# Three-block transformer: convolution and differential attention, gated spatial mixing, sliding-window attention

A Trainium2 kernel in Tile, and a series of changes to it. Each change is traced through the code, then its result is given.

Most activations are kept feature-major in up to 81 `ring` tiles of [128, 512], and every weight piece goes from a `raw` tile into a high part and a low part so that `mm3` can form each product from three matmuls. The generators for attention, convolution, normalisation and residuals are interleaved with the main matmul stream by `Flow`, a clock kept at build time that decides where each instruction is written in the code. Accumulators take the 8 PSUM banks, ScalarE and VectorE evacuate them, GpSimd does some SBUF additions and powers, and DMAs load weights ahead of use. `tc.manual_schedule()` keeps the written order, and Tile derives all semaphores and slot waits from the accesses. Pieces named in `KEPT` are split into `ring` tiles, because both token halves read them.

## The inputs

The reference program's inputs, by name, type and shape:

~~~text
x: float32 [1, 512, 1024]
p: float32 [1, 1, 512, 256]
pre_norm_gain: float32 [1, 1024]
w_in: float32 [1, 1024, 4096]
lambda_q1: float32 [1, 64]
lambda_k1: float32 [1, 64]
lambda_q2: float32 [1, 64]
lambda_k2: float32 [1, 64]
subln_gain: float32 [1, 128]
conv_w: float32 [1, 3, 512]
w_out: float32 [1, 1024, 1024]
post_norm_gain: float32 [1, 1024]
w_ple_proj: float32 [1, 256, 1024]
ple_norm_gain: float32 [1, 1024]
w_ple_gate: float32 [1, 1024, 1024]
a_w_in_2: float32 [1, 1024, 6144]
a_ln_g_2: float32 [1, 2048]
a_ln_b_2: float32 [1, 2048]
a_w_s_2: float32 [1, 8, 128, 128]
a_b_s_2: float32 [1, 8, 128]
a_w_out_2: float32 [1, 2048, 1024]
a_pre_g_2: float32 [1, 1024]
a_post_g_2: float32 [1, 1024]
kv_norm_g_2: float32 [1024]
w_k_2: float32 [1024, 256]
w_v_2: float32 [1024, 256]
b_w_in_2: float32 [1, 1024, 2048]
b_sinks_2: float32 [1, 16]
b_w_out_2: float32 [1, 1024, 1024]
b_pre_g_2: float32 [1, 1024]
b_post_g_2: float32 [1, 1024]
~~~

## The kernel

This version passes the check below.

~~~python
import heapq
import math
from contextlib import ExitStack
import concourse.bass as bass
import concourse.tile as tile
from concourse import mybir
from concourse.masks import make_identity
from concourse._compat import with_exitstack
F32 = mybir.dt.float32
F32R = mybir.dt.float32r
AF = mybir.ActivationFunctionType
ALU = mybir.AluOpType
AX = mybir.AxisListType
PSUM = bass.MemoryType.PSUM
P = 128
T = 512
NT = T // P
KD = 8
EPS = 1e-6
SUBLN_EPS = 1e-5
NEG = -1e30
RING = 81
WRAW = 3
WHL = 3
AHEAD_RAW = 5
AHEAD_HL = 2
LAG_S = 2
F_HALF = 7
POOL_NORM = True
POOL_RES = (1, 2, 3, 4, 5, 6, 7)
HB_WAIT = 1000
POOL_ST6 = True
POOL_TAIL = (0, 2, 4)
PACE_A, PACE_B, PACE_LN = 5000, 5500, 8000
WARM = 8
V_PRE, V_POST, V_PLE, V_APRE, V_APOST, V_KV, V_BPRE, V_BPOST = (8 * i for i in range(8))
V_LNG, V_LNB = 64, 80
V_SUB = 96
V_CONV = 97
NVEC = 109
H_NSL, H_ISL, H_QSC = 0, 16, 32
NCST = 40
HALF = (slice(0, 256), slice(256, 512))
SLOPE_A = [2.0 ** (-8 * (h + 1) / 4) for h in range(4)]
SLOPE_B = [2.0 ** (-8.0 * (h + 1) / 16) for h in range(16)]
R_SINK = 0
R_LAM = 16
NROW = 16 + 256
KEPT = [("a_w_out", i) for i in range(8 + 2 * (F_HALF - 4), 16)] + [("w_kv", i) for i in range(4)]
SEQ = (
    [("w_in", i) for i in (0, 1, 2, 3, 4, 5, 8, 9, 10, 11, 6, 7, 12, 13, 14, 15)]
    + [("w_in", 16 + 4 * part + h) for h in range(4) for part in range(4)]
    + [("w_out", i) for i in range(8)]
    + [("w_ple", i) for i in range(2)]
    + [("w_gate", i) for i in range(8)]
    + [("a_w_in", i) for i in range(16)]
    + [("a_w_in", 16 + 16 * z + f) for f in range(16) for z in range(2)]
    + [("a_w_out", i) for i in range(16)]
    + [("w_kv", i) for i in range(4)]
    + [("b_w_in", i) for i in range(16)]
    + [("b_w_out", i) for i in (0, 1, 2, 3, 4, 5, 6, 7, 8, 9, 10, 11, 4, 5, 6, 7)]
)
class Flow:
    LAT = 130.0
    def __init__(self):
        self.eng = dict(pe=0.0, dve=0.0, act=0.0, pool=0.0, dma=0.0)
        self.ready = {}
        self.heap, self.conds = [], []
        self.seq = 0
    @property
    def t(self):
        return self.eng["pe"]
    def at(self, aps):
        return max((self.ready.get(a.tensor.name, 0.0) + self.LAT for a in aps), default=0.0)
    def op(self, engine, cost, out, ins, after=0.0):
        end = max(self.eng[engine], self.at(ins), after) + cost
        self.eng[engine] = end
        for o in out:
            self.ready[o.tensor.name] = end
    def spawn(self, gen):
        self.seq += 1
        self._step(gen, self.seq)
    def _step(self, gen, seq):
        try:
            w = next(gen)
        except StopIteration:
            return
        if callable(w):
            self.conds.append((w, seq, gen))
        else:
            at = self.t + w if isinstance(w, (int, float)) else self.at(w)
            heapq.heappush(self.heap, (at, seq, gen))
    def _poll(self):
        again = True
        while again:
            again = False
            for c in list(self.conds):
                if c[0]():
                    self.conds.remove(c)
                    self._step(c[2], c[1])
                    again = True
    def tick(self):
        while self.heap and self.heap[0][0] <= self.t:
            _, seq, gen = heapq.heappop(self.heap)
            self._step(gen, seq)
        self._poll()
    def until(self, cond):
        self._poll()
        while not cond():
            at, seq, gen = heapq.heappop(self.heap)
            self.eng["pe"] = max(self.t, at)
            self._step(gen, seq)
            self._poll()
    def drain(self):
        self.until(lambda: not self.heap and not self.conds)
@with_exitstack
def block(ctx: ExitStack, tc: tile.TileContext, xT, pT, w_in, w_out, w_ple, w_gate, a_w_in, a_w_out,
          w_kv, b_w_in, b_w_out, vecs, rows, bs_rows, csts, w_sT, tri, tabA, tabB, out):
    nc = tc.nc
    drams = dict(w_in=w_in, w_out=w_out, w_ple=w_ple, w_gate=w_gate, a_w_in=a_w_in, a_w_out=a_w_out,
                 w_kv=w_kv, b_w_in=b_w_in, b_w_out=b_w_out)
    const = ctx.enter_context(tc.tile_pool(name="const", bufs=1))
    ring = ctx.enter_context(tc.tile_pool(name="ring", bufs=RING))
    wraw = ctx.enter_context(tc.tile_pool(name="wraw", bufs=WRAW))
    whl = ctx.enter_context(tc.tile_pool(name="whl", bufs=WHL))
    small = ctx.enter_context(tc.tile_pool(name="small", bufs=6))
    psum = ctx.enter_context(tc.tile_pool(name="psum", bufs=8, space=PSUM))
    F = Flow()
    uid = [0]
    def nm(s):
        uid[0] += 1
        return f"{s}_{uid[0]}"
    def rt(name, dt=F32):
        return ring.tile([P, T], dt, tag="r", name=nm(name))
    def rt2(name):
        return rt(name + "h", F32R), rt(name + "l", F32R)
    def pst(name):
        return psum.tile([P, T], F32, tag="ps", name=nm(name))
    def sm(name, n):
        return small.tile([P, n], F32, tag=f"s{n}", name=nm(name))
    def size(a):
        return math.prod(a.shape[1:])
    def is_ap(*args):
        return [a for a in args if not isinstance(a, (int, float, type(None)))]
    def act(o, a, func, bias=0.0, scale=1.0, accum_out=None, after=0.0):
        nc.scalar.activation(o, a, func, bias=bias, scale=scale, accum_out=accum_out)
        ex = is_ap(bias, scale, accum_out)
        F.op("act", 80 + 0.84 * size(o) + 93 * len(ex), [o] + is_ap(accum_out), [a] + is_ap(bias, scale), after)
    def stt(o, a, sc, b, op0, op1):
        nc.vector.scalar_tensor_tensor(o, a, sc, b, op0, op1)
        F.op("dve", 70 + 1.04 * size(o) + 65 * len(is_ap(sc)), [o], [a, b] + is_ap(sc))
    def tt(o, a, b, op, after=0.0):
        nc.vector.tensor_tensor(o, a, b, op)
        F.op("dve", 70 + 1.04 * size(o), [o], [a, b], after)
    def ptt(o, a, b, op):
        nc.gpsimd.tensor_tensor(o, a, b, op)
        F.op("pool", 700 if op == ALU.pow else 100 + 2.4 * size(o), [o], [a, b])
    def ts(o, a, s0, s1, op0, op1=None):
        if op1 is None:
            nc.vector.tensor_scalar(o, a, s0, None, op0)
        else:
            nc.vector.tensor_scalar(o, a, s0, s1, op0, op1)
        F.op("dve", 70 + 0.8 * size(o), [o], [a] + is_ap(s0, s1))
    def addmax(o, a, b, s0, mx):
        nc.vector.tensor_tensor_reduce(o, a, b, 1.0, s0, ALU.add, ALU.max, mx)
        F.op("dve", 90 + 1.04 * size(o), [o, mx], [a, b] + is_ap(s0))
    def recip(o, a):
        nc.vector.reciprocal(o, a)
        F.op("dve", 70 + 8 * size(o), [o], [a])
    def vcopy(o, a):
        nc.vector.tensor_copy(o, a)
        F.op("dve", 70 + 0.8 * size(o), [o], [a])
    def dma(q, o, a, kb=256):
        q.dma_start(o, a)
        F.eng["dma"] = max(F.eng["dma"], F.t) + kb * 2.9
        F.ready[o.tensor.name] = F.eng["dma"] + 2000
    def mm(o, a, b, start, stop, cost=None):
        nc.tensor.matmul(o, a, b, start=start, stop=stop)
        F.op("pe", cost or max(107.0, 2 + b.shape[-1] / 2.4), [o], [a, b])
    def mm3(o, a, b, first, last):
        (ah, al), (bh, bl) = a, b
        mm(o, ah, bh, first, False)
        mm(o, ah, bl, False, False)
        mm(o, al, bh, False, last)
    def transpose(o, a):
        nc.tensor.transpose(o, a, ident)
        F.op("pe", 114, [o], [a])
    raws, hls, wpos = {}, {}, [0, 0, 0]
    def wsplit(n):
        raw = raws.pop(n)
        t0 = F.t
        if SEQ[n] in KEPT:
            his, los = [[rt("wk", F32R) for _ in range(2)] for _ in range(2)]
        else:
            hi = whl.tile([P, 1024], F32R, tag="hi", name=nm("whi"))
            lo = whl.tile([P, 1024], F32R, tag="lo", name=nm("wlo"))
            his, los = [[w[:, :512], w[:, 512:]] for w in (hi, lo)]
        for c in range(2):
            r = raw[:, c * 512:(c + 1) * 512]
            act(his[c], r, AF.Copy, after=t0)
            yield [his[c]]
            tt(los[c], r, his[c].bitcast(F32), ALU.subtract, after=t0)
        def part(a, n):
            return his[a // 512][:, a % 512:a % 512 + n], los[a // 512][:, a % 512:a % 512 + n]
        hls[n] = part
    def wload(cur):
        while wpos[0] < min(len(SEQ), cur + AHEAD_RAW + 1):
            name, i = SEQ[wpos[0]]
            raw = wraw.tile([P, 1024], F32, tag="raw", name=nm("raw"))
            raws[wpos[0]] = raw
            if wpos[0] < 3:
                for k in range(2):
                    c = slice(k * 512, k * 512 + 512)
                    dma(nc.sync, raw[:, c], drams[name][i][:, c])
                    dma(nc.sync, x[2 * wpos[0] + k], xT[2 * wpos[0] + k])
                if wpos[0] == 2:
                    for k in (6, 7):
                        dma(nc.sync, x[k], xT[k])
            else:
                dma(nc.sync, raw, drams[name][i], 512)
            wpos[0] += 1
    def wfill(cur):
        wload(cur)
        while wpos[1] < min(len(SEQ), cur + AHEAD_HL + 1):
            wpos[1] += 1
            F.spawn(wsplit(wpos[1] - 1))
    def wget(name, i):
        cur = wpos[2]
        assert SEQ[cur] == (name, i), (SEQ[cur], name, i)
        wfill(cur)
        wpos[2] += 1
        need(hls, cur)
        return hls.pop(cur)
    def need(d, *keys):
        F.until(lambda: all(k in d for k in keys))
        return d[keys[0]]
    def hneed(d, k, half):
        if half is None:
            return need(d, k)
        a = need(d, (k, half))
        return [t[:, HALF[half]] for t in a]
    def fm(name, c0, acts, n=KD, half=None, ws=None):
        o = pst(name)
        if half is not None:
            o = o[:, HALF[half]]
        for k in range(n):
            if k % 8 == 0:
                w = ws[k // 8] if ws else wget(name, c0 + k // 8)
            a = hneed(acts, k, half)
            mm3(o, w(k % 8 * P, P), a, k == 0, k == n - 1)
            F.tick()
        return o
    def ko(name, c0, acts, n=KD, half=None):
        os = [pst(name) for _ in range(4)]
        if half is not None:
            os = [o[:, HALF[half]] for o in os]
        for k in range(n):
            if k % 2 == 0:
                w = wget(name, c0 + k // 2)
            a = hneed(acts, k, half)
            for f in range(4):
                mm3(os[f], w(k % 2 * 512 + f * P, P), a, k == 0, k == n - 1)
                F.tick()
        return os
    def tm(name, c0, acts):
        os = [pst(name) for _ in range(NT)]
        for k in range(KD):
            if k % 2 == 0:
                w = wget(name, c0 + k // 2)
            a = need(acts, k)
            for t in range(NT):
                q = slice(t * P, (t + 1) * P)
                mm3(os[t], (a[0][:, q], a[1][:, q]), w(k % 2 * 512, 512), k == 0, k == KD - 1)
                F.tick()
        return os
    def gsplit(src, d, key, name, gain=None, dst=None):
        hi, lo = dst or rt2(name)
        if gain is None:
            act(hi, src, AF.Copy)
        else:
            act(hi, src, AF.Copy, scale=gain)
        yield [hi]
        if gain is None:
            tt(lo, src, hi.bitcast(F32), ALU.subtract)
        else:
            stt(lo, src, gain, hi.bitcast(F32), ALU.mult, ALU.subtract)
        if d is not None:
            d[key] = (hi, lo)
    class Stat:
        def __init__(self, n=KD, split=False, add2=None):
            self.total, self.split = n, split
            self.add2 = add2 or tt
            self.acc, self.n, self.last = [None] * 2, [0] * 2, [None] * 2
        def add(self, src, half=None):
            c, hs = (slice(0, T), (0, 1)) if half is None else (HALF[half], (half,))
            sq = rt("sq")
            act(sq[:, c], src if src.shape[-1] == c.stop - c.start else src[:, c], AF.Square)
            yield [sq]
            n = self.n[hs[0]]
            for h in hs:
                self.n[h] += 1
            if n == 0:
                for h in hs:
                    self.acc[h] = sq
            elif self.split and n == self.total - 1:
                for h in hs:
                    self.last[h] = sq
            else:
                a = self.acc[hs[0]]
                self.add2(a[:, c], a[:, c], sq[:, c], ALU.add)
        def parts(self):
            return [[a for a in (self.acc[h], self.last[h]) if a is not None] for h in range(2)]
    def cols(parts, name, n, eps, half=None):
        ts_ = range(NT) if half is None else (2 * half, 2 * half + 1)
        o = pst("st")
        for t in ts_:
            for i, a in enumerate(parts[t // 2]):
                mm(o[:, t:t + 1], a[:, t * P:(t + 1) * P], ones, i == 0, i == len(parts[t // 2]) - 1, 214)
        var = sm("var", NT)
        c = slice(ts_[0], ts_[-1] + 1)
        ts(var[:, c], o[:, c], 1.0 / n, eps, ALU.mult, ALU.add)
        r = small.tile([P, NT], F32, tag="rstd", name=nm("rstd"), bufs=4)
        ptt(r[:, c], var[:, c], mhalf[:, c], ALU.pow)
        return r
    def bcast(r, half=None):
        o = pst("bc")
        for t in range(NT) if half is None else (2 * half, 2 * half + 1):
            mm(o[:, t * P:(t + 1) * P], r[:, t:t + 1].to_broadcast([P, P]), ident, True, True, 224)
        return o
    def norm(stat, d, name, n=1024, eps=EPS, copy=True, half=None):
        key = name if half is None else (name, half)
        yield lambda: all(stat.n[h] == stat.total for h in ((0, 1) if half is None else (half,)))
        p = stat.parts()
        yield p[0] + p[1] if half is None else p[half]
        r = cols(p, name, n, eps, half)
        d[name + "c" if half is None else (name + "c", half)] = r
        yield [r]
        o = bcast(r, half)
        if copy:
            rb = rt(name + "rb")
            act(rb, o, AF.Copy)
            d[key] = rb
        else:
            d[key] = o
    D = {}
    x = [rt("x") for _ in range(KD)]
    vec = const.tile([P, NVEC], F32, name="vec")
    nc.sync.dma_start(vec, vecs)
    row = const.tile([P, NROW], F32, name="row")
    nc.gpsimd.dma_start(row, rows)
    cst = const.tile([P, NCST], F32, name="cst")
    nc.gpsimd.dma_start(cst, csts)
    tbA = const.tile([P, T], F32, name="tbA")
    nc.gpsimd.dma_start(tbA, tabA)
    tbB = const.tile([P, 256], F32, name="tbB")
    nc.gpsimd.dma_start(tbB, tabB)
    ident = const.tile([P, P], F32, name="ident")
    make_identity(nc, ident)
    ones = const.tile([P, 1], F32, name="ones")
    nc.vector.memset(ones, 1.0)
    onesq = const.tile([P, P], F32, name="onesq")
    nc.vector.memset(onesq, 1.0)
    mhalf = const.tile([P, 16], F32, name="mhalf")
    nc.vector.memset(mhalf, -0.5)
    def v1(base, j):
        return vec[:, base + j:base + j + 1]
    def half_silu2(ps, rb, name, d, key):
        z = rt(name)
        tt(z, ps, rb, ALU.mult)
        th = rt(name + "t")
        act(th, z, AF.Tanh, scale=0.5)
        yield [th]
        o = rt(name + "s")
        stt(o, th, 1.0, z, ALU.add, ALU.mult)
        d[key] = o
    h1 = {}
    wload(0)
    warm = pst("warm")
    for _ in range(WARM):
        nc.tensor.matmul(warm[:, :P], onesq, onesq, start=True, stop=True)
    st = Stat()
    def first_stat(k):
        yield 1500 * k
        yield from st.add(x[k])
    w = None
    for k in range(KD):
        if k < 2 * WHL:
            if k % 2 == 0:
                w = wsplit(k // 2)
                next(w)
                wpos[1] += 1
        hi, lo = rt2("h1")
        act(hi, x[k], AF.Copy, scale=v1(V_PRE, k))
        if k < 2 * WHL:
            next(w, None)
        stt(lo, x[k], v1(V_PRE, k), hi.bitcast(F32), ALU.mult, ALU.subtract)
        h1[k] = hi, lo
    for k in range(KD):
        F.spawn(first_stat(k))
    F.spawn(norm(st, D, "n1"))
    lambda_init = 0.8 - 0.6 * math.exp(-0.3 * 0)
    nlam = const.tile([P, 1], F32, name="nlam")
    gsub = const.tile([P, 1], F32, name="gsub")
    hg = const.tile([P, KD], F32, name="hg")
    def lam():
        yield 20000
        pr = small.tile([P, 64], F32, tag="lampr", name="lampr", bufs=1)
        ls = sm("ls", 2)
        for i in range(2):
            c = R_LAM + 128 * i
            tt(pr, row[:, c:c + 64], row[:, c + 64:c + 128], ALU.mult)
            nc.vector.tensor_reduce(ls[:, i:i + 1], pr, AX.X, ALU.add)
        le = sm("le", 2)
        act(le, ls, AF.Exp)
        yield [le]
        tt(nlam, le[:, 1:2], le[:, 0:1], ALU.subtract)
        ts(nlam, nlam, lambda_init, None, ALU.subtract)
        ts(gsub, vec[:, V_SUB:V_SUB + 1], 0.5 * (1.0 - lambda_init), None, ALU.mult)
        ts(hg, vec[:, V_PLE:V_PLE + KD], 0.5, None, ALU.mult)
        D["lam"] = True
    F.spawn(lam())
    Q, K, V = {}, {}, {}
    LO, HI = slice(0, 64), slice(64, 128)
    def ev_q(o, scale, rb, d, key):
        yield lambda: rb in D
        f = rt("ev")
        stt(f, o, scale, D[rb], ALU.mult, ALU.mult)
        st = [rt("qs", F32R) for _ in range(2)]
        act(st[0][LO], f[LO], AF.Copy)
        act(st[1][HI], f[HI], AF.Copy)
        yield st
        tt(st[0][HI], f[LO], st[0][LO].bitcast(F32), ALU.subtract)
        tt(st[1][LO], f[HI], st[1][HI].bitcast(F32), ALU.subtract)
        d[key] = st
    def ev_k(o, rb, d, key):
        yield lambda: rb in D
        f = rt("ev")
        tt(f, o, D[rb], ALU.mult)
        got = []
        for a, b in ((LO, HI), (HI, LO)):
            kh = rt("kh", F32R)
            act(kh[a], f[a], AF.Copy)
            vcopy(kh[b], f[a])
            got.append([kh])
        yield [got[0][0], got[1][0]]
        for i, (a, b) in enumerate(((LO, HI), (HI, LO))):
            kl = rt("kl", F32R)
            for c in (a, b):
                tt(kl[c], f[a], got[i][0][a].bitcast(F32), ALU.subtract)
            got[i].append(kl)
        d[key] = got
    def scores(o, q, k):
        mm(o, q, k[0], True, False)
        mm(o, q, k[1], False, True)
    def ev_rows(o, t, d, key):
        f = rt("ev")
        ts(f, o, D["n1c"][:, t:t + 1], None, ALU.mult)
        yield from gsplit(f, d, key, "v")
    A, MIX, SZA, done = {}, {}, {}, [0] * 4
    def attn_unit(h, b):
        kk = (b + 1) * P
        qs = slice(b * P, (b + 1) * P)
        nmx = sm("nmx", 2)
        ssum = sm("ssum", 2)
        es = []
        for m in range(2):
            o = pst("sc")
            scores(o[:, :kk], Q[h][m][:, qs], [a[:, :kk] for a in K[h][m]])
            es.append(o)
        yield es
        for m in range(2):
            o = es[m]
            es[m] = rt("s")
            addmax(es[m][:, :kk], o[:, :kk], tbA[:, T - kk:], -3e38, nmx[:, m:m + 1])
        neg = sm("neg", 2)
        ts(neg, nmx, -SLOPE_A[h], None, ALU.mult)
        for m in range(2):
            act(es[m][:, :kk], es[m][:, :kk], AF.Exp, bias=neg[:, m:m + 1], scale=SLOPE_A[h],
                accum_out=ssum[:, m:m + 1])
        yield es
        yield lambda: "lam" in D
        rs = sm("rs", 2)
        recip(rs, ssum)
        tt(rs[:, 1:2], rs[:, 1:2], nlam, ALU.mult)
        ts(es[0][:, :kk], es[0][:, :kk], rs[:, 0:1], None, ALU.mult)
        stt(es[0][:, :kk], es[1][:, :kk], rs[:, 1:2], es[0][:, :kk], ALU.mult, ALU.add)
        yield [es[0]]
        if (h, 0) not in A:
            for j in range(NT):
                A[h, j] = rt2("pt")
        o = pst("tr")
        for j in range(b + 1):
            js = slice(j * P, (j + 1) * P)
            transpose(o[:, js], es[0][:, js])
        for j in range(b + 1):
            act(A[h, j][0][:, qs], o[:, j * P:(j + 1) * P], AF.Copy)
        yield [A[h, b][0]]
        for j in range(b + 1):
            tt(A[h, j][1][:, qs], o[:, j * P:(j + 1) * P], A[h, j][0][:, qs].bitcast(F32), ALU.subtract)
        done[h] += 1
        if done[h] == NT:
            yield [A[h, NT - 1][1]]
            yield from attn_pv(h)
    def attn_pv(h):
        yield lambda: all(j in V for j in range(NT))
        yield [a for j in range(NT) for a in V[j]]
        o = pst("pv")
        d = slice(h * P, (h + 1) * P)
        for j in range(NT):
            c = slice(j * P, T)
            ph, pl = A.pop((h, j))
            mm3(o[:, c], [a[:, d] for a in V[j]], (ph[:, c], pl[:, c]), j == 0, j == NT - 1)
        yield [o]
        sq = rt("asq")
        act(sq, o, AF.Square)
        yield [sq]
        r = cols([[sq], [sq]], "an", P, SUBLN_EPS)
        yield [r]
        bc = bcast(r)
        rb = rt("anrb")
        act(rb, bc, AF.Copy)
        yield [rb]
        at = rt("at")
        stt(at, o, gsub, rb, ALU.mult, ALU.mult)
        yield lambda: h in SZA
        tt(at, at, SZA[h], ALU.mult)
        yield [at]
        yield from gsplit(at, MIX, 3 + h, "ya")
    def attn_master():
        for h in range(4):
            yield lambda: h in Q and h in K
            yield [K[h][1][1], Q[h][1]]
            for b in range(NT):
                F.spawn(attn_unit(h, b))
                yield PACE_A
    C = {}
    def ev_mul(o, rb, key):
        f = rt(key[0])
        tt(f, o, rb, ALU.mult)
        C[key] = f
        return
        yield
    def conv(h, o, rb):
        uf = rt("uf")
        tt(uf, o, rb, ALU.mult)
        g = rt("g")
        ptt(g, C.pop(("c", h)), uf, ALU.mult)
        yield [g]
        cv = rt("cv")
        act(cv, g, AF.Copy, scale=v1(V_CONV, 8 + h))
        yield [cv]
        for i in (1, 2):
            stt(cv[:, i:], g[:, :T - i], v1(V_CONV, 8 - 4 * i + h), cv[:, i:], ALU.mult, ALU.add)
        yield lambda: ("b", h) in C
        b = C.pop(("b", h))
        tt(cv, cv, b, ALU.mult)
        yield lambda: ("z", h) in C
        tt(cv, cv, C.pop(("z", h)), ALU.mult)
        yield [cv]
        yield from gsplit(cv, MIX, h if h < 3 else 7, "yc")
    def ev_b(o, rb, key):
        f = rt("b")
        stt(f, o, 0.5, rb, ALU.mult, ALU.mult)
        C[key] = f
        return
        yield
    os = ko("w_in", 0, h1)
    for h in range(4):
        F.spawn(ev_q(os[h], 64 ** -0.5 / SLOPE_A[h], "n1", Q, h))
    F.spawn(attn_master())
    for h in range(2):
        F.spawn(ev_k(fm("w_in", 4 + h, h1), "n1", K, h))
    for t, o in enumerate(tm("w_in", 8, h1)):
        F.spawn(ev_rows(o, t, V, t))
    for h in range(2, 4):
        F.spawn(ev_k(fm("w_in", 4 + h, h1), "n1", K, h))
    rb1 = need(D, "n1")
    for h in range(4):
        F.spawn(half_silu2(fm("w_in", 12 + h, h1), rb1, "za", SZA, h))
    for h in range(4):
        F.spawn(half_silu2(fm("w_in", 16 + h, h1), rb1, "zc", C, ("z", h)))
        F.spawn(ev_b(fm("w_in", 20 + h, h1), rb1, ("b", h)))
        F.spawn(ev_mul(fm("w_in", 24 + h, h1), rb1, ("c", h)))
        F.spawn(conv(h, fm("w_in", 28 + h, h1), rb1))
    def ev_out(o, ys, st, base, f, half=None):
        c = slice(0, T) if half is None else HALF[half]
        if f not in ys:
            ys[f] = rt("y")
        sq = st.add(o, half)
        w = next(sq)
        act(ys[f][:, c], o, AF.Copy, scale=v1(base, f))
        yield w
        yield from sq
    def residual(res, ys, key, xs, sp, gain, half=None):
        dk = key if half is None else (key, half)
        c = slice(0, T) if half is None else HALF[half]
        yield lambda: dk in D
        yield [D[dk]]
        rb = D[dk][:, c]
        prev = None
        for f in range(KD):
            y = ys[f]
            tt(y[:, c], y[:, c], rb, ALU.mult)
            if f not in xs:
                xs[f] = y
                sp["t", f] = rt2("res")
            o = y
            (ptt if f in POOL_RES else tt)(o[:, c], y[:, c], res[f][:, c], ALU.add)
            hi, lo = sp["t", f]
            act(hi[:, c], o[:, c], AF.Copy, scale=1.0 if gain is None else v1(gain, f))
            if prev is not None:
                res_lo(*prev)
            prev = (o[:, c], hi[:, c], lo[:, c], gain, f, sp, half)
            yield [y]
        yield [prev[1]]
        res_lo(*prev)
    def res_lo(o, hi, lo, gain, f, sp, half):
        if gain is None:
            tt(lo, o, hi.bitcast(F32), ALU.subtract)
        else:
            stt(lo, o, v1(gain, f), hi.bitcast(F32), ALU.mult, ALU.subtract)
        sp[f if half is None else (f, half)] = sp["t", f]
    xr = [rt("xr") for _ in range(KD)]
    for k in range(KD):
        dma(nc.sync, xr[k], xT[k])
    PP = {}
    for k in range(2):
        t = rt("p")
        dma(nc.sync, t, pT[k])
        F.spawn(gsplit(t, PP, k, "p"))
    st, ys = Stat(split=True), {}
    for f, o in enumerate(ko("w_out", 0, MIX)):
        F.spawn(ev_out(o, ys, st, V_POST, f))
    for f in range(4, 8):
        F.spawn(ev_out(fm("w_out", f, MIX), ys, st, V_POST, f))
    F.spawn(norm(st, D, "n2", copy=False))
    X2, G2, E = {}, {}, {}
    F.spawn(residual(xr, ys, "n2", X2, G2, None))
    st_e = Stat()
    def ev_e(o, f):
        e = rt("e")
        act(e, o, AF.Copy)
        E["raw", f] = e
        yield lambda: all(k in G2 for k in range(KD))
        yield 700 * f
        yield from st_e.add(e)
    def e_norm():
        yield from norm(st_e, D, "n3")
        for f in range(KD):
            e = E.pop(("raw", f))
            stt(e, e, hg[:, f:f + 1], D["n3"], ALU.mult, ALU.mult)
            E[f] = e
            yield [e]
    for c in range(2):
        w = wget("w_ple", c)
        for i in range(4):
            o = pst("e")
            for k in range(2):
                mm3(o, w((i * 2 + k) * P, P), need(PP, k), k == 0, k == 1)
                F.tick()
            F.spawn(ev_e(o, c * 4 + i))
    F.spawn(e_norm())
    X3, H2 = {}, {}
    st4 = Stat()
    def ev_gate(o, f):
        th = rt("th")
        act(th, o, AF.Tanh, scale=0.5)
        yield [th]
        yield lambda: f in E
        stt(th, th, 1.0, E.pop(f), ALU.add, ALU.mult)
        y = rt("x3")
        tt(y, th, X2.pop(f), ALU.add)
        X3[f] = y
        yield [y]
        yield from gsplit(y, H2, f, "h2", v1(V_APRE, f))
        yield from st4.add(y)
    for f, o in enumerate(ko("w_gate", 0, G2)):
        F.spawn(ev_gate(o, f))
    for f in range(4, 8):
        F.spawn(ev_gate(fm("w_gate", f, G2), f))
    F.spawn(norm(st4, D, "n4"))
    VR, VN, BN, S = {}, {}, {}, {}
    def ev_gv(o, t, c):
        yield lambda: "n4c" in D
        f = rt("gv")
        act(f, o, AF.Gelu_apprx_tanh, scale=D["n4c"][:, t:t + 1])
        VR[t, c] = f
        yield [f]
        if c == 0:
            BN[t] = small.tile([P, 4, 6], F32, tag="bns", name=nm("bns"), bufs=4)
        nc.vector.bn_stats(BN[t][:, c], f)
        F.op("dve", 600, [BN[t]], [f])
        if c == 3:
            mv = small.tile([P, 2], F32, tag="mv", name=nm("mv"), bufs=4)
            nc.vector.bn_aggr(mv, BN[t])
            F.op("dve", 100, [mv], [BN[t]])
            var = sm("lnv", 1)
            ts(var, mv[:, 1:2], EPS, None, ALU.add)
            r = small.tile([P, 1], F32, tag="lnr", name=nm("lnr"), bufs=4)
            ptt(r, var, mhalf[:, :1], ALU.pow)
            BN["mv", t] = (mv, r)
    def ln(c):
        for t in range(NT):
            yield lambda: ("mv", t) in BN
            mv, r = BN["mv", t]
            f = VR.pop((t, c))
            ts(f, f, mv[:, 0:1], r, ALU.subtract, ALU.mult)
            F.spawn(gsplit(f, VN, (t, c), "vn"))
            yield [f]
    def ln_all():
        for c in range(4):
            yield from ln(c)
            yield PACE_LN
    def spatial_weights():
        wst = [rt("wst"), rt("wst")]
        trit = const.tile([P, P], F32, name="trit")
        dma(nc.sync, trit, tri, 64)
        for i in range(2):
            dma(nc.sync, wst[i], w_sT[i])
        yield wst
        for i in range(2):
            v = wst[i].rearrange("p (g t) -> p g t", t=P)
            tt(v, v, trit.unsqueeze(1).to_broadcast([P, 4, P]), ALU.mult)
        for i in range(4):
            w = rt("ws", F32R)
            v = w.rearrange("p (g s t) -> p g s t", s=2, t=P)
            src = wst[i // 2][:, i % 2 * 256:i % 2 * 256 + 256].rearrange("p (g t) -> p g t", t=P)
            yield [wst[i // 2]]
            yield from gsplit(src, None, None, "ws", None, (v[:, :, 0], v[:, :, 1]))
            S["w", i] = w
        for i in range(2):
            o = pst("rs")
            mm(o, onesq, wst[i], True, True, 865)
            b = rt("bs")
            dma(nc.sync, b, bs_rows[i])
            rs = rt("rs")
            yield [o]
            act(rs, o, AF.Copy)
            S["rs", i], S["bs", i] = rs, b
    F.spawn(spatial_weights())
    for c in range(4):
        for t, o in enumerate(tm("a_w_in", 4 * c, H2)):
            F.spawn(ev_gv(o, t, c))
    F.spawn(ln_all())
    rb4 = need(D, "n4")
    Y2, UZ = {}, {}
    def ev_u(o, f):
        u = rt("gu")
        tt(u, o, rb4, ALU.mult)
        act(u, u, AF.Gelu_apprx_tanh)
        UZ["u", f] = u
        return
        yield
    def ev_z(o, f):
        yield from half_silu2(o, rb4, "gz", UZ, ("z", f))
        u = UZ.pop(("u", f))
        stt(u, u, 0.5, UZ.pop(("z", f)), ALU.mult, ALU.mult)
        UZ[f] = u
    def spatial(f):
        g, c = f // 2, f // 4
        cs = slice((f % 4) * P, (f % 4 + 1) * P)
        gs = slice((g % 4) * P, (g % 4 + 1) * P)
        for t in range(NT):
            need(VN, (t, c))
        need(S, ("w", g // 2), ("rs", g // 4))
        w = S["w", g // 2][:, g % 2 * 256:g % 2 * 256 + 256]
        os = [pst("sp") for _ in range(2)]
        for t in range(NT):
            o = os[t // 2][:, HALF[t % 2]]
            mm(o, VN[t, c][0][:, cs], w, True, False)
            mm(o, VN[t, c][1][:, cs], w, False, True)
            F.tick()
        F.spawn(ev_sp(os, f, g, gs))
    def ev_sp(os, f, g, gs):
        b2 = small.tile([P, P], F32, tag="b2", name=nm("b2"), bufs=2)
        stt(b2, S["rs", g // 4][:, gs], v1(V_LNB, f), S["bs", g // 4][:, gs], ALU.mult, ALU.add)
        s = rt("sp")
        yield [os[0]]
        for i in range(2):
            sv = s[:, HALF[i]].rearrange("p (n t) -> p n t", t=P)
            ov = os[i].rearrange("p (n s t) -> p n s t", s=2, t=P)
            stt(sv, ov[:, :, 1], v1(V_LNG, f), b2.unsqueeze(1).to_broadcast([P, 2, P]), ALU.mult, ALU.add)
            stt(sv, ov[:, :, 0], v1(V_LNG, f), sv, ALU.mult, ALU.add)
        yield lambda: f in UZ
        tt(s, s, UZ.pop(f), ALU.mult)
        yield [s]
        yield from gsplit(s, Y2, f, "y2")
    for f in range(16):
        F.spawn(ev_u(fm("a_w_in", 16 + f, H2), f))
        F.spawn(ev_z(fm("a_w_in", 32 + f, H2), f))
        if f >= LAG_S:
            spatial(f - LAG_S)
    for f in range(16 - LAG_S, 16):
        spatial(f)
    st, ys = Stat(split=True), {}
    for f, o in enumerate(ko("a_w_out", 0, Y2, 16)):
        F.spawn(ev_out(o, ys, st, V_APOST, f))
    HH, HK, HB = {}, {}, {}
    YH = {}
    for k in range(16):
        need(Y2, k)
        YH[k, 0] = YH[k, 1] = Y2[k]
    for f in range(4, F_HALF):
        F.spawn(ev_out(fm("a_w_out", 8 + 2 * (f - 4), Y2, 16), ys, st, V_APOST, f))
    ws = {}
    for half in range(2):
        for f in range(F_HALF, 8):
            for i in range(2):
                if half == 0:
                    ws[f, i] = wget("a_w_out", 8 + 2 * (f - 4) + i)
            F.spawn(ev_out(fm("a_w_out", 0, YH, 16, half, [ws[f, 0], ws[f, 1]]), ys, st, V_APOST, f, half))
        F.spawn(norm(st, D, "n5", copy=False, half=half))
        F.spawn(residual(X3, ys, "n5", HH, HK, V_KV, half))
    st6 = Stat(add2=ptt if POOL_ST6 else None)
    def h_stat(half):
        for f in range(KD):
            yield lambda: (f, half) in HK
            F.spawn(st6.add(HH[f], half))
    def h_b():
        for f in range(KD):
            yield lambda: (f, 1) in HK
            yield HB_WAIT
            F.spawn(gsplit(HH[f], HB, f, "hb", v1(V_BPRE, f)))
    F.spawn(h_b())
    F.spawn(h_stat(0))
    F.spawn(h_stat(1))
    ok = [pst("kv") for _ in range(4)]
    for half in range(2):
        hs = HALF[half]
        for k in range(KD):
            if k % 2 == 0 and half == 0:
                ws[k // 2] = wget("w_kv", k // 2)
            w = ws[k // 2]
            a = hneed(HK, k, half)
            c = k % 2 * 512
            for i in range(2):
                mm3(ok[i][:, hs], w(c + i * P, P), a, k == 0, k == KD - 1)
                F.tick()
            for t in range(2):
                q = slice(t * P, (t + 1) * P)
                mm3(ok[2 + t][:, hs], (a[0][:, q], a[1][:, q]), w(c + 256, 256), k == 0, k == KD - 1)
                F.tick()
    F.spawn(norm(st6, D, "n6"))
    KS, VZ, QB, SZB, YB, TB = {}, {}, {}, {}, {}, {}
    def ev_v(o, t):
        yield lambda: "n6" in D
        f = rt("vf")
        ts(f[:, :256], o, D["n6c"][:, t:t + 1], None, ALU.mult)
        hi, lo = rt2("vz")
        hv = hi.rearrange("p (h c) -> p h c", c=P)
        lv = lo.rearrange("p (h c) -> p h c", c=P)
        fv = f[:, :256].rearrange("p (h d) -> p h d", d=64)
        for s in range(2):
            nz = slice(64 * s, 64 * s + 64)
            zz = slice(64 - 64 * s, 128 - 64 * s)
            act(hv[:, s::2, nz], fv[:, s::2], AF.Copy)
            nc.gpsimd.memset(hv[:, s::2, zz].bitcast(F32), 0.0)
            nc.gpsimd.memset(lv[:, s::2, zz].bitcast(F32), 0.0)
        yield [hv]
        for s in range(2):
            nz = slice(64 * s, 64 * s + 64)
            tt(lv[:, s::2, nz], fv[:, s::2], hv[:, s::2, nz].bitcast(F32), ALU.subtract)
        VZ[t] = (hv, lv)
    for i in range(2):
        F.spawn(ev_k(ok[i], "n6", KS, i))
    for t in range(NT):
        F.spawn(ev_v(ok[2 + t % 2][:, HALF[t // 2]], t))
    sinkp = const.tile([P, 16], F32, name="sinkp")
    tt(sinkp, row[:, R_SINK:R_SINK + 16], cst[:, H_ISL:H_ISL + 16], ALU.mult)
    PO = {}
    def swa_unit(pr, b, s):
        nb = 1 if b == 0 else 2
        kw = nb * P
        ksl = slice((b + 1) * P - kw, (b + 1) * P)
        bq = slice(b * P, (b + 1) * P)
        h0 = 8 * pr + 4 * s
        mx = sm("bmx", 4)
        sums = sm("bsum", 4)
        os = [pst("bsc"), pst("bsc")]
        oo = [os[i // 2][:, (i % 2) * 256:(i % 2) * 256 + kw] for i in range(4)]
        for i in range(4):
            scores(oo[i], QB[4 * pr + i][s][:, bq], [a[:, ksl] for a in KS[pr][s]])
        yield os
        es = [rt("be"), rt("be")]
        ev = [es[i // 2][:, (i % 2) * 256:(i % 2) * 256 + kw] for i in range(4)]
        for i in range(4):
            addmax(ev[i], oo[i], tbB[:, 256 - kw:], sinkp[:, h0 + i:h0 + i + 1], mx[:, i:i + 1])
        neg = sm("bneg", 4)
        tt(neg, mx, cst[:, H_NSL + h0:H_NSL + h0 + 4], ALU.mult)
        for i in range(4):
            act(ev[i], ev[i], AF.Exp, bias=neg[:, i:i + 1], scale=SLOPE_B[h0 + i], accum_out=sums[:, i:i + 1])
        dn = sm("bdn", 4)
        tt(dn, neg, row[:, R_SINK + h0:R_SINK + h0 + 4], ALU.add)
        act(dn, dn, AF.Exp)
        yield [dn]
        tt(dn, dn, sums, ALU.add)
        rd = sm("brd", 4)
        recip(rd, dn)
        for j in range(2):
            e = es[j].rearrange("p (i k) -> p i k", k=256)[:, :, :kw]
            r = rd[:, 2 * j:2 * j + 2].unsqueeze(2).to_broadcast([P, 2, kw])
            (ptt if POOL_NORM else tt)(e, e, r, ALU.mult)
        yield es
        hd = 2 * pr + s
        if (pr, b) not in PO:
            PO[pr, b] = [pst("bpv"), 0]
        po = PO[pr, b]
        pts = []
        for kb in range(nb):
            o = pst("btr")
            for i in range(4):
                transpose(o[:, i * P:(i + 1) * P], ev[i][:, kb * P:(kb + 1) * P])
            pts.append({})
            yield from gsplit(o, pts[-1], 0, "bp")
        yield [a for p in pts for a in p[0]]
        for kb in range(nb):
            t = b - nb + 1 + kb
            yield lambda: t in VZ
            mm3(po[0], [a[:, hd] for a in VZ[t]], pts[kb][0], po[1] == 0, po[1] == 2 * nb - 1)
            po[1] += 1
        if po[1] == 2 * nb:
            yield lambda: all(4 * pr + i in SZB for i in range(4))
            yield [po[0]]
            if (pr, "y") not in PO:
                PO[pr, "y"] = [rt2("yb") for _ in range(4)]
            yb = PO[pr, "y"]
            y = rt("y4")
            for i in range(4):
                stt(y[:, i * P:(i + 1) * P], po[0][:, i * P:(i + 1) * P], 0.5, SZB[4 * pr + i][:, bq],
                    ALU.mult, ALU.mult)
            for i in range(4):
                act(yb[i][0][:, bq], y[:, i * P:(i + 1) * P], AF.Copy)
            yield [yb[3][0]]
            for i in range(4):
                tt(yb[i][1][:, bq], y[:, i * P:(i + 1) * P], yb[i][0][:, bq].bitcast(F32), ALU.subtract)
            half = b // 2
            PO[pr, "n", half] = PO.get((pr, "n", half), 0) + 1
            if PO[pr, "n", half] == 2:
                for i in range(4):
                    YB[4 * pr + i, half] = yb[i]
    def swa_master():
        order = [(pr, b) for pr in range(2) for b in (0, 1)] + [(pr, b) for b in (2, 3) for pr in range(2)]
        for pr, b in order:
            yield lambda: pr in KS and all(4 * pr + i in QB for i in range(4))
            yield [QB[4 * pr + 3][1], KS[pr][1][1]]
            for s in range(2):
                F.spawn(swa_unit(pr, b, s))
                yield PACE_B
    for i in range(8):
        F.spawn(ev_q(fm("b_w_in", i, HB), cst[:, H_QSC + i:H_QSC + i + 1], "n6", QB, i))
        if i == 3:
            F.spawn(swa_master())
    rb6 = need(D, "n6")
    for i in range(8):
        F.spawn(half_silu2(fm("b_w_in", 8 + i, HB), rb6, "bz", SZB, i))
    st, ys = Stat(split=True), {}
    def tail(half):
        c = HALF[half]
        yield lambda: ("n7", half) in D
        yield [D["n7", half]]
        for f in range(KD):
            y = ys[f][:, c]
            tt(y, y, D["n7", half][:, c], ALU.mult)
            (ptt if f in POOL_TAIL else tt)(y, y, HH[f][:, c], ALU.add)
            (nc.scalar if f % 2 and half else nc.sync).dma_start(out[f][:, c], y)
            if half == 0:
                yield [y]
    for f in range(8):
        F.spawn(ev_out(fm("b_w_out", f, YB, half=0), ys, st, V_BPOST, f, 0))
    F.spawn(norm(st, D, "n7", copy=False, half=0))
    F.spawn(tail(0))
    for f, o in enumerate(ko("b_w_out", 8, YB, half=1)):
        F.spawn(ev_out(o, ys, st, V_BPOST, f, 1))
    for f in range(4, 8):
        F.spawn(ev_out(fm("b_w_out", f, YB, half=1), ys, st, V_BPOST, f, 1))
    F.spawn(norm(st, D, "n7", copy=False, half=1))
    F.spawn(tail(1))
    F.drain()
_ORDER = ["xT", "pT", "w_in", "w_out", "w_ple", "w_gate", "a_w_in", "a_w_out", "w_kv", "b_w_in", "b_w_out",
          "vecs", "rows", "bs_rows", "csts", "w_sT", "tri", "tabA", "tabB"]
def _layout(i):
    import numpy as np
    def fm(w):
        k, f = w.shape
        return w.reshape(k // 1024, 8, P, f // P, P).transpose(3, 0, 2, 1, 4).reshape(-1, P, 1024)
    def tm(w):
        k, f = w.shape
        return w.reshape(k // 256, 2, P, f // 512, 512).transpose(3, 0, 2, 1, 4).reshape(-1, P, 1024)
    def half(w):
        return np.concatenate([tm(w[:, :512]), fm(w[:, 512:])])
    a = {}
    a["xT"] = i["x"][0].T.reshape(8, P, T)
    a["pT"] = i["p"][0, 0].T.reshape(2, P, T)
    w = i["w_in"][0]
    q, k, v, za, b, c, u, zc = (w[:, 512 * j:512 * j + 512] for j in range(8))
    a["w_in"] = np.concatenate([tm(q), fm(k), tm(v), fm(za), fm(zc), fm(b), fm(c), fm(u)])
    a["w_out"] = half(i["w_out"][0].reshape(8, P, 1024)[[4, 5, 6, 0, 1, 2, 3, 7]].reshape(1024, 1024))
    w = i["w_ple_proj"][0]
    a["w_ple"] = w.reshape(2, P, 2, 4, P).transpose(2, 1, 3, 0, 4).reshape(2, P, 1024)
    a["w_gate"] = half(i["w_ple_gate"][0])
    w = i["a_w_in_2"][0]
    a["a_w_in"] = np.concatenate([tm(w[:, 2048:4096]), fm(w[:, :2048]), fm(w[:, 4096:])])
    a["a_w_out"] = half(i["a_w_out_2"][0])
    a["w_kv"] = tm(np.concatenate([i["w_k_2"], i["w_v_2"]], axis=1))
    heads = [8 * p + 4 * s + j for p in range(2) for j in range(4) for s in range(2)]
    cols = np.concatenate([np.arange(64 * h, 64 * h + 64) for h in heads])
    w = i["b_w_in_2"][0]
    a["b_w_in"] = np.concatenate([fm(w[:, :1024][:, cols]), fm(w[:, 1024:][:, cols])])
    w = i["b_w_out_2"][0][cols]
    a["b_w_out"] = np.concatenate([fm(w), tm(w[:, :512])])
    feat = [i[n].reshape(-1, P).T for n in ("pre_norm_gain", "post_norm_gain", "ple_norm_gain", "a_pre_g_2",
                                            "a_post_g_2", "kv_norm_g_2", "b_pre_g_2", "b_post_g_2",
                                            "a_ln_g_2", "a_ln_b_2", "subln_gain", "conv_w")]
    a["vecs"] = np.concatenate(feat, axis=1)
    lam = [i[n].reshape(-1) for n in ("lambda_q1", "lambda_k1", "lambda_q2", "lambda_k2")]
    r = np.concatenate([i["b_sinks_2"].reshape(-1)] + lam)
    a["rows"] = np.broadcast_to(r, (P, NROW))
    a["bs_rows"] = np.broadcast_to(i["a_b_s_2"].reshape(2, 1, 512), (2, P, 512))
    a["w_sT"] = i["a_w_s_2"][0].transpose(2, 0, 1).reshape(P, 2, 512).transpose(1, 0, 2)
    f32 = np.float32
    s, t = np.arange(P)[:, None], np.arange(P)[None]
    a["tri"] = (t >= s).astype(f32)
    r, c = np.arange(P)[:, None], np.arange(T)[None]
    d = np.abs(r - (c - 384)).astype(f32)
    ok = (c - 384) // 64 <= r // 64
    a["tabA"] = np.where(ok, -d, f32(NEG)).astype(f32)
    c = np.arange(256)[None]
    d = (128 + r - c).astype(f32)
    a["tabB"] = np.where((d >= 0) & (d < 128), -d, f32(NEG)).astype(f32)
    sl = np.array(SLOPE_B, f32)
    qsc = np.array([[64 ** -0.5 / SLOPE_B[8 * (t // 4) + 4 * (p // 64) + t % 4] for t in range(8)] for p in range(P)])
    a["csts"] = np.concatenate([np.tile(-sl, (P, 1)), np.tile((1 / sl.astype(np.float64)), (P, 1)), qsc], axis=1).astype(f32)
    return {n: np.ascontiguousarray(a[n]) for n in _ORDER}
def build(shapes):
    import concourse.bacc as bacc
    nc = bacc.Bacc("TRN2", target_bir_lowering=False, num_devices=1)
    args = [nc.dram_tensor(f"in_{n}", shapes[n], F32, kind="ExternalInput").ap() for n in _ORDER]
    o = nc.dram_tensor("out_0", (8, P, T), F32, kind="ExternalOutput").ap()
    with tile.TileContext(nc) as tc, tc.manual_schedule():
        block(tc, *args, o)
    return nc
def kernel(**inputs):
    import numpy as np
    from concourse.bass_utils import run_bass_kernel_spmd
    a = _layout({n: np.asarray(v) for n, v in inputs.items()})
    nc = build({n: v.shape for n, v in a.items()})
    r = run_bass_kernel_spmd(nc, [{f"in_{n}": v for n, v in a.items()}], core_ids=[0])
    got = np.asarray(r.results[0]["out_0"]).reshape(1024, T)
    return np.ascontiguousarray(got.T).reshape(1, T, 1024)
~~~

## The check

Each version is built for the chip and then run in the instruction-level simulator with its race detector on. The run must end, and the outputs must be finite and agree with the reference within bounds. A version can fail by a data race (a PSUM bank conflict among them), a semaphore race, a deadlock, NaN or inf, wrong values, a read of memory that it has not written, or a refusal by the build. The simulator fills memory that was never written with NaN and refuses most reads of bytes that still belong to an earlier tile. Tile gives a tile its slot at its first write; tiles of one tag take their slots in the order in which the code first writes them, while other ready work may be reordered; a deadlock over slots is found when the kernel is built.

## Change 1, to the kernel above

~~~diff
--- before.py
+++ after.py
@@ -24,14 +24,14 @@
 WHL = 3
 AHEAD_RAW = 5
 AHEAD_HL = 2
-LAG_S = 2
+LAG_S = 3
 F_HALF = 7
 POOL_NORM = True
 POOL_RES = (1, 2, 3, 4, 5, 6, 7)
 HB_WAIT = 1000
 POOL_ST6 = True
-POOL_TAIL = (0, 2, 4)
-PACE_A, PACE_B, PACE_LN = 5000, 5500, 8000
+POOL_TAIL = (1, 3, 5)
+PACE_A, PACE_B, PACE_LN = 6000, 5500, 8000
 WARM = 8
 V_PRE, V_POST, V_PLE, V_APRE, V_APOST, V_KV, V_BPRE, V_BPOST = (8 * i for i in range(8))
 V_LNG, V_LNB = 64, 80
~~~

The change raises `LAG_S` from 2 to 3 and `PACE_A` from 5000 to 6000, and moves the `POOL_TAIL` additions from features 0, 2, 4 to 1, 3, 5. Two things are to be checked: whether the 81 `ring` slots cover the tiles live while `spatial` trails `ev_u` and `ev_z` by three features, and whether the re-paced `attn_unit` emissions leave every `psum` and `ring` slot wait satisfiable.

In the `a_w_in` loop the `ring` tiles with accesses still to come are 8 in `X3`, 16 in `H2`, `rb4`, 32 in `VN` and 8 in `S`. Before `spatial(3)`, `Y2` adds 6, `UZ` 4 for features 3 to 6, `ev_z(6)` 3 and `ev_sp` 1, which makes 79. `spatial(3)` reads `VN[t, 0]` and `S["w", 0]` for the last time and so releases 9, and before `spatial(7)` the count is 78. `RING = 81` covers it.

`attn_unit` holds two `sc` banks until its `addmax` pair, then one `tr`. `tm("w_in", 8, h1)` holds four, and `attn_pv` takes none until `V` is complete: 7 of 8. Afterwards `fm` holds one, and with `pv` and a brief `st` or `bc` the sum is 6. Sixteen units at 6000 end before `ko("w_out", 0, MIX)`, since the 23 `fm` calls and `tm` cost 139 µs. In this phase `ring` peaks while `SZA` fills: `h1` and `rb1` 17, `V` 8, `Q` and `K` 18, `A` 16, `SZA` 4, `MIX` 2, scratch 10, thus 75. `POOL_TAIL` only picks the engine that adds two SBUF tiles.

Verdict: it passes the check.

Result: the version passed the check.

## Change 2, to the kernel above

~~~diff
--- before.py
+++ after.py
@@ -189,7 +189,7 @@
     def wsplit(n):
         raw = raws.pop(n)
         t0 = F.t
-        if SEQ[n] in KEPT:
+        if n in KEPT:
             his, los = [[rt("wk", F32R) for _ in range(2)] for _ in range(2)]
         else:
             hi = whl.tile([P, 1024], F32R, tag="hi", name=nm("whi"))
~~~

In `wsplit`, the test that selects `ring` tiles instead of `whl` tiles now looks up the index `n` in `KEPT` rather than the pair `SEQ[n]`. Two things are to be checked: whether the `a_w_out` pieces in `ws` keep their slots until the second `half` has read them, and whether the four `w_kv` pieces can all stay live across both halves in the pool that holds them.

`KEPT` holds pairs such as `("a_w_out", 14)`, while `n` is an integer position in `SEQ`. The test is false for every piece, so all pieces take `hi` and `lo` slots, and `WHL = 3`. `ws` keeps pieces 14 and 15 of `a_w_out` for both halves. With `AHEAD_HL = 2`, `wget` of 14 starts splitting `w_kv` 0, the third holder, and `wget` of 15 writes `act(his[c], r, AF.Copy, after=t0)` for `w_kv` 1, which waits for piece 14's slot.

ScalarE is in order, so the `AF.Square` of feature 7, half 0, stands behind that wait. `cols` for `("n5", 0)` reads this square, and `Flow` writes it on TensorE near `k = 2` of the half 1 `fm`. Matmuls run in program order, so the reads of piece 14 up to `k = 7` follow `cols`, and piece 14 stays held. The circle closes. The second copy of `w_kv` 0 is also stuck, so `raw` for `w_kv` 3 finds `w_kv` 0 to 2 in all three slots.

The four `w_kv` pieces, live across both halves, would exceed three slots too, but their loop comes later.

Verdict: it deadlocks.

Result: the version deadlocked.

~~~text
DeadlockException: Deadlock detected!
Tile raw_1175_5854 (needed by I-5855, InstDMACopy from kernel.py::174) is waiting for a slot of tag 'raw' of pool 'wraw' (bufs=3); all of that tag's slots are held by raw_1161_5748, raw_1167_5785, raw_1170_5818.
Tile whi_1179_5861 (needed by I-5863, InstActivation from kernel.py::146) is waiting for a slot of tag 'hi' of pool 'whl' (bufs=3); all of that tag's slots are held by whi_1168_5787, whi_1171_5820, whi_1176_5856.
If the tiles on a line above must be live at the same time, raise bufs= for their tag or give some of them another tag.
  line 1046, in kernel: nc = build({n: v.shape for n, v in a.items()})
  line 1039, in build: with tile.TileContext(nc) as tc, tc.manual_schedule():
~~~

## Change 3, on top of change 1

~~~diff
--- before.py
+++ after.py
@@ -208,14 +208,11 @@
             name, i = SEQ[wpos[0]]
             raw = wraw.tile([P, 1024], F32, tag="raw", name=nm("raw"))
             raws[wpos[0]] = raw
-            if wpos[0] < 3:
-                for k in range(2):
-                    c = slice(k * 512, k * 512 + 512)
+            if wpos[0] < 4:
+                for k in (2 * wpos[0], 2 * wpos[0] + 1):
+                    c = slice(k % 2 * 512, k % 2 * 512 + 512)
                     dma(nc.sync, raw[:, c], drams[name][i][:, c])
-                    dma(nc.sync, x[2 * wpos[0] + k], xT[2 * wpos[0] + k])
-                if wpos[0] == 2:
-                    for k in (6, 7):
-                        dma(nc.sync, x[k], xT[k])
+                    dma(nc.sync, x[k], xT[k])
             else:
                 dma(nc.sync, raw, drams[name][i], 512)
             wpos[0] += 1
~~~

In `wload`, the first four weight pieces instead of three are loaded in halves, each half followed by one `x` tile, so `x[6]` and `x[7]` follow the halves of the fourth `raw`. Two things are to be checked: whether every `raw` half and `x` tile is loaded exactly once, and whether `wsplit(0)` can release its `raw` slot without depending on the first writes of `x[6]` and `x[7]`.

`wpos[0]` runs from 0 to 3 in the new branch, and `k` takes `2 * wpos[0]` and `2 * wpos[0] + 1`. `k % 2` selects columns 0 to 511 and then 512 to 1023 of `raw`, and the eight values of `k` name `x[0]` to `x[7]`. Every half and every `x` tile is loaded once.

`wload(0)` writes all of this on `nc.sync` before any split. `WRAW = 3`, so the first half of piece 3 waits for piece 0's slot, and `x[6]` and `x[7]` stand behind it on that queue. Piece 0 is released only after the second `act(his[c], r, AF.Copy, after=t0)` of `wsplit(0)` and its subtraction. ScalarE is a strict FIFO, as the Trainium skill (PSUM — Partial Sum Buffer) states, and this `act` follows `act(hi, x[k], AF.Copy, scale=v1(V_PRE, k))` of `k = 0`. That `hi` is a tile of tag `r`, first written in the code after `x[6]` and `x[7]`, so it must wait for both, however many of the 81 slots are free.

Piece 3 waits for piece 0, piece 0 for `hi`, `hi` for `x[6]`, and `x[6]` for piece 3. Pieces 1 and 2 hold the other two slots and are split later.

Verdict: it deadlocks.

Result: the version deadlocked.

~~~text
DeadlockException: Deadlock detected!
Tile raw_12_119 (needed by I-120, InstDMACopy from kernel.py::174) is waiting for a slot of tag 'raw' of pool 'wraw' (bufs=3); all of that tag's slots are held by raw_10_109, raw_11_114, raw_9_104.
If the tiles on a line above must be live at the same time, raise bufs= for their tag or give some of them another tag.
  line 1043, in kernel: nc = build({n: v.shape for n, v in a.items()})
  line 1036, in build: with tile.TileContext(nc) as tc, tc.manual_schedule():
~~~
